# A change to a kernel

A Trainium2 kernel in raw Bass. Each change is traced through the code before it is run; then its result is given, and at the end why.

## The inputs

From the reference program:

~~~python
D_MODEL = 1024
BATCH = 1
SEQ = 512
DEPTH = 1
CHUNK = 64
Q_BLOCK = 128
MEM_LEN = 256
SB_HEADS = 8
SB_HEAD_DIM = 64
SB_W = SB_HEADS * SB_HEAD_DIM
RET_HEADS = 8
RET_QK_DIM = 64
RET_V_DIM = 128
RET_QK_W = RET_HEADS * RET_QK_DIM
RET_V_W = RET_HEADS * RET_V_DIM
ROPE_BASE = 10000.0
IN_SPLITS = (SB_W, SB_W, SB_W, RET_QK_W, RET_QK_W, RET_V_W, RET_V_W, D_MODEL, D_MODEL)
IN_W = sum(IN_SPLITS)
X_HEADS = 4
X_HEAD_DIM = D_MODEL // X_HEADS
N_EXPERTS = 32
TOP_K = 4
D_FF = D_MODEL
SWIGLU_LIMIT = 7.0
SWIGLU_ALPHA = 1.702
EXPERT_BLOCK = 128
NORM_EPS = 1e-5
kernel_name = "hybrid_stickbreak_retention_xattn_moe"
_drawn_inputs = setup_inputs
def setup_inputs(seed: int = 0) -> dict:
    key = jax.random.key(seed)
    ks = jax.random.split(key, 20)
    f32 = jnp.float32
    def w(k, shape, fan_in):
        return jax.random.normal(k, shape, f32) * fan_in ** -0.5
    def gain(k, shape):
        return 1.0 + 0.02 * jax.random.normal(k, shape, f32)
    L = DEPTH
    return {
        "x": jax.random.normal(ks[0], (BATCH, SEQ, D_MODEL), f32),
        "mem": jax.random.normal(ks[1], (BATCH, MEM_LEN, D_MODEL), f32),
        "g_mix": gain(ks[2], (L, D_MODEL)),
        "w_in": w(ks[3], (L, D_MODEL, IN_W), D_MODEL),
        "w_sb_o": w(ks[4], (L, SB_W, D_MODEL), SB_W),
        "w_ret_o": w(ks[5], (L, RET_V_W, D_MODEL), RET_V_W),
        "w_mix_out": w(ks[6], (L, D_MODEL, D_MODEL), D_MODEL),
        "g_xattn": gain(ks[7], (L, D_MODEL)),
        "g_mem": gain(ks[8], (L, D_MODEL)),
        "w_cq": w(ks[9], (L, D_MODEL, D_MODEL), D_MODEL),
        "w_ckv": w(ks[10], (L, D_MODEL, 2 * D_MODEL), D_MODEL),
        "w_co": w(ks[11], (L, D_MODEL, D_MODEL), D_MODEL),
        "g_moe": gain(ks[12], (L, D_MODEL)),
        "w_router": w(ks[13], (L, D_MODEL, N_EXPERTS), D_MODEL),
        "b_router": 0.01 * jax.random.normal(ks[14], (L, N_EXPERTS), f32),
        "w_exp_in": w(ks[15], (L, N_EXPERTS, D_MODEL, 2 * D_FF), D_MODEL),
        "b_exp_in": 0.01 * jax.random.normal(ks[16], (L, N_EXPERTS, 2 * D_FF), f32),
        "w_exp_out": w(ks[17], (L, N_EXPERTS, D_FF, D_MODEL), D_FF),
        "b_exp_out": 0.01 * jax.random.normal(ks[18], (L, N_EXPERTS, D_MODEL), f32),
        "g_final": gain(ks[19], (D_MODEL,)),
    }
def setup_inputs(seed=0):
    import zlib
    import numpy as np
    out = dict(_drawn_inputs(seed))
    spreads = {}
    factors = {'g_xattn': 3.022,
     'g_mem': 4.384,
     'b_exp_in': 37.054,
     'b_exp_out': 42.805,
     'g_final': 8.027,
     'g_moe': 5.034,
     'b_router': 7.202}
    for name, (base, spread) in spreads.items():
        noise = np.random.default_rng([zlib.crc32(name.encode()), seed]).standard_normal(out[name].shape)
        drawn = base * np.exp(spread * noise) if base else spread * noise
        out[name] = __import__('jax').numpy.asarray(drawn.astype(out[name].dtype))
    for name, factor in factors.items():
        out[name] = (out[name] * factor).astype(out[name].dtype)
    return out
~~~

## The kernel

This version passes the check below. Parts that the changes do not touch are left out, as marked.

~~~python
import itertools
from contextlib import ExitStack
import numpy as np
import concourse.bass as bass
from concourse import mybir
ALU = mybir.AluOpType
ACT = mybir.ActivationFunctionType
F32 = mybir.dt.float32
F32R = mybir.dt.float32r
BF16 = mybir.dt.bfloat16
U32 = mybir.dt.uint32
AX = mybir.AxisListType
P = 128
T = 512
TT = T // P
# ... lines 16 to 22 left out
NE = 32
# ... lines 24 to 29 left out
GR = 3
CAP = 32 * GR
SMALL = 15
BIG = NE - SMALL
CYCLE = (3, 2)
# ... lines 35 to 38 left out
OVER = (T * TOPK - 1) // CAP
# ... lines 40 to 51 left out
SILU_MAX = float(np.float32(ALPHA * LIMIT / (1.0 + np.exp(-ALPHA * LIMIT))))
# ... lines 53 to 68 left out
def groups(p):
    return GR if p < 2 else CYCLE[p % 2]
# ... lines 71 to 95 left out
class Joined:
    def __init__(self, first, rest, n):
        self.first, self.rest, self.n = first, rest, n
    def __getitem__(self, at):
        p, k, cut = at
        return (self.first if k < self.n else self.rest)[p, k, cut]
# ... lines 102 to 122 left out
def layer_kernel(nc, x, mem, w_in, w_sb_o, w_ret_o, w_mix_out, w_cq, w_ckv, w_co,
                 g_moe, w_router, b_router, w_exp_in, b_exp_in, w_exp_out, b_exp_out, g_final, gains,
                 c_mats, c_rot, c_dec, c_tok, out):
    slabs, DENSE, outs_total = lay_slabs()
    assert DENSE % RAW == 0
    DP = 2 * DENSE
    with ExitStack() as ctx:
        def sb(name, shape, dt=F32):
            return ctx.enter_context(nc.sbuf_tensor(name, shape, dt))
        def sem(name):
            return ctx.enter_context(nc.semaphore(name))
        dense = ExitStack()
        def early(name, shape, dt=F32):
# ... lines 136 to 142 stand in the diff
        ps = ctx.enter_context(nc.psum_tensor("ps", [P, 8, 512], F32))
        op2 = early("op2", [P, 4096], F32R)
        raw = early("raw", [P, RAW, CH])
        wh = early("wh", [P, SPL, PC], F32R)
        wl = early("wl", [P, SPL, PC], F32R)
        oph = early("oph", [P, KT * T], F32R)
        opl = early("opl", [P, KT * T], F32R)
        acts = early("acts", [P, 3072], F32R)
        bias = early("bias", [P, BC], F32R)
        bsel = early("bsel", [P, P], F32R)
        dense.close()
        ring = sb("ring", [P, EC, CH])
        moe = sb("moe", [P, 5120 + 4 * CH])
        bias_f = moe[:, 8192:8192 + 3 * D]
        bias_b = sb("bias_b", [P, 2 * D + D], BF16)
        sel_c = sb("sel_c", [P, 3, 32], BF16)
# ... lines 159 to 200 left out
        before, ones, iota, exp_rows = (mats2[:, n, :] for n in range(4))
# ... lines 202 to 205 left out
        logit_t = spare[:, 256:768]
        ss_more = xmax
        at = 12928
        names = {}
        for name, n in (("top", 32), ("topi", 32), ("idxf", 16), ("gate", 16), ("gsum", 4), ("grec", 4), ("nmax", 4),
                        ("oh", 512), ("sel", 128), ("slot", 128), ("cnt", 32), ("slots", TT * NC), ("brt", 32), ("tabi", 32),
                        ("nov", 1), ("tokf", 2 * TT), ("key", 32), ("ord", 32), ("shift", 32),
                        ("dense", TT * NE), ("parts", 3 * TT * NE // 2)):
            names[name] = w_(at, n)
            at += n
        assert at <= 15104
        square = (logit_t, names["oh"], names["slots"][:, 0:512])
        w_rt = spare[:, 0:256].rearrange("p (k n) -> p k n", k=KT)
        top = names["top"].rearrange("p (t n) -> p t n", t=TT)
        topi = names["topi"].bitcast(U32).rearrange("p (t n) -> p t n", t=TT)
# ... lines 221 to 235 stand in the diff
        sel = names["sel"].rearrange("p (t e) -> p t e", t=TT)
        slot = names["slot"].rearrange("p (t e) -> p t e", t=TT)
        slots = names["slots"].rearrange("p (t c) -> p t c", t=TT)
        table = names["tabi"][0:1, :].bitcast(U32)
        order = names["ord"][0:1, :].bitcast(U32)
        n_over = names["nov"][0:1, :].bitcast(U32)
        larger = moe[:, 1792:1792 + NE * NE].rearrange("p (e f) -> p e f", e=NE)
        holder = moe[0:1, 2816:2816 + NE * NE].rearrange("p (e f) -> p e f", e=NE)
        place = moe[:, 3840:3840 + NE]
        order_f = moe[0:1, 3904:3904 + NE]
        OB = (BLK - 1) * NE
        ov_ex, ov_pos, ov_c = (names["oh"][0:1, OB * n:OB * n + OB] for n in range(3))
# ... lines 248 to 253 left out
        tok_row, tok_acc = ([buf[0:1, at + CAP * b:at + CAP * b + CAP].bitcast(U32) for b in range(2)]
                            for buf, at in ((moe, 768), (spare, 960)))
        y_cols = spare[:, 0:GR * 256]
        def act_t(g):
            return m_(3328, g * 256).rearrange("p (h j s n) -> p h j s n", h=2, j=g, s=4)
        glu_s = m_(1792, GR * 256).rearrange("p (j a n) -> p j a n", j=GR, a=2)
        act_n = m_(2560, GR * 256).rearrange("p (j a n) -> p j a n", j=GR, a=2)
        y_sb = m_(4096, GR * 256).rearrange("p (j n) -> p j n", j=GR)
        pick = m_(4864, TT * CAP // 2).bitcast(BF16).rearrange("p (t n) -> p t n", t=TT)
        pick_f = m_(4096, TT * CAP).rearrange("p (t n) -> p t n", t=TT)
# ... lines 264 to 315 left out
        bias_turn, at_made, at_kept, y_kept, order_ready = (
            sem(n) for n in ("bias_turn", "at_made", "at_kept", "y_kept", "order_ready"))
        f_last = sem("f_last")
        yt_made, yt_kept, acc_done, acc_pool, acc_step, acc_zero, row_kept = (
            sem(n) for n in ("yt_made", "yt_kept", "acc_done", "acc_pool", "acc_step", "acc_zero", "row_kept"))
        rows_saved, back_done, over_used = (sem(n) for n in ("rows_saved", "back_done", "over_used"))
        found_out, spread_done, now_ready = (sem(n) for n in ("found_out", "spread_done", "now_ready"))
# ... lines 323 to 345 left out
        def expert_chunk(e, c):
            if c < W1:
                return w_exp_in[0, bass.ds(e, 1), c * P:(c + 1) * P, :].rearrange("o p n -> p (o n)")
            q = c - W1
            return w_exp_out[0, bass.ds(e, 1), 2 * P * q:2 * P * q + 2 * P, :].rearrange("o (p a) n -> p (o a n)", a=2)
# ... lines 351 to 390 left out
        def load_some(engine, row, at):
            return nc.values_load_multi_w_load_instructions(
                row[:, bass.ds(at, 8)], engines=[engine], min_val=0, max_val=T - 1,
                skip_runtime_bounds_check_because="the row is clamped to the last token when it is written")[1]
        def pool_copies(n):
            return sum(2 * groups(k) for k in range(1, n + 1))
        def add_columns(engine, add, row, g, lo, hi, wait=None):
            columns = y_cols[:, 0:g * 256].rearrange("p (h j s n) -> p s h j n", h=2, j=g, s=4)
            for s in range(lo, hi, 8):
                for i, token in enumerate(load_tokens(engine, row, s)):
                    if wait is not None and s + i:
                        wait(s + i)
                    at = acc_t[:, :, bass.ds(token, 1)].rearrange("p (s h) n -> p s h n", h=2)
                    j, n = divmod(s + i, 32)
                    ins = add(at, at, columns[:, :, :, j, n:n + 1], ALU.add)
# ... lines 406 to 410 left out
        def _(sp):
# ... lines 412 to 436 left out
            def expert_at(n):
                return sp.value_load(order[0:1, bass.ds(n, 1)], min_val=0, max_val=NE - 1)
# ... lines 439 to 471 left out
            with sp.If(n > 0):
                with sp.Fori(0, OVER) as j:
                    with sp.If(j < n):
                        b = sp.value_load(table[0:1, bass.ds(j, 1)], min_val=0, max_val=OB - 1)
# ... lines 476 to 486 left out
        def _(pool):
            pool.dma_start(ident, c_mats[0]).then_inc(in_mats, 16)
# ... lines 489 to 511 left out
            for r in range(3):
                rows = slice(32 * r, 32 * r + 32)
                pool.dma_start(bias_f[rows, 0:2 * D], b_exp_in[0]).then_inc(in_bias, 16)
                pool.dma_start(bias_f[rows, 2 * D:3 * D], b_exp_out[0]).then_inc(in_bias, 16)
# ... lines 516 to 538 left out
            def expert_at(n):
                return pool.value_load(order[0:1, bass.ds(n, 1)], min_val=0, max_val=NE - 1)
            def bias_of(dst, e):
                nc.gpsimd.tensor_copy(dst, exp_rows[0:96, bass.ds(e, 1)].to_broadcast([96, 32])).then_inc(sel_ready, 1)
            def bias_on(old, e=None):
                bias_of(sel_old, old)
# ... lines 545 to 547 left out
            def copy_part(b, g):
                with pool.Fori(2 * g, 4 * g) as eight:
                    for i, token in enumerate(load_some(mybir.EngineType.Pool, tok_row[b], eight * 8)):
                        ins = nc.gpsimd.tensor_copy(x_t(g, b)[:, :, bass.ds(eight * 8 + i, 1)], h_cols[:, :, bass.ds(token, 1)])
                    ins.then_inc(x_pool, 1)
            def add_rows(n, g, b, first=None):
                pool.wait_ge(row_kept, n + 1)
# ... lines 555 to 557 left out
                pool.sem_inc(bias_turn, 1)
                columns = y_cols[:, 0:g * 256].rearrange("p (h j s n) -> p s h j n", h=2, j=g, s=4)
                first = 32 * g - 32 if first is None else first
                for j in range(first // 32, g):
                    with pool.Fori(max(first - 32 * j, 0) // 8, 4) as eight:
                        for i, token in enumerate(load_some(mybir.EngineType.Pool, tok_acc[b], eight * 8 + 32 * j)):
                            at = acc_t[:, :, bass.ds(token, 1)].rearrange("p (s h) n -> p s h n", h=2)
                            ins = nc.gpsimd.tensor_tensor(at, at, columns[:, :, :, j, bass.ds(eight * 8 + i, 1)], ALU.add)
                        ins.then_inc(acc_pool, 1)
            pool.wait_ge(row_ready, 2)
            copy_part(1, groups(1))
            pool.wait_ge(order_ready, 1)
            def step(p, i, old, e):
                pool.wait_ge(sel_used, p + 1)
                pool.sem_inc(bias_turn, 1)
                bias_on(old, e)
                pool.wait_ge(row_ready, p + 3)
                pool.sem_inc(bias_turn, 1)
# ... lines 576 to 578 left out
            add_rows(0, groups(0), 0)
            step(2, 0, expert_at(2), expert_at(3))
            add_rows(1, groups(1), 1)
# ... lines 582 to 593 left out
            add_rows(NE - 2, CYCLE[0], 0, CAP // 2)
# ... lines 595 to 598 left out
            with pool.If(n > 0):
                with pool.Fori(0, OVER) as j:
                    with pool.If(j < n):
                        b = pool.value_load(table[0:1, bass.ds(j, 1)], min_val=0, max_val=OB - 1)
# ... lines 603 to 606 left out
                        pool.sem_inc(bias_turn, 1)
                        copy_part(0, GR)
        @block.scalar
        def _(act):
# ... lines 611 to 643 left out
            def operand_hi(dst, n0, tiles, cols, gain=None, first_tr=0, first=0, banks=(4, 5, 6, 7)):
                for k in range(first, tiles):
# ... lines 646 to 828 left out
            def copy_part(b, g):
                with act.Fori(0, 2 * g) as eight:
                    for i, token in enumerate(load_some(mybir.EngineType.Activation, tok_row[b], eight * 8)):
                        ins = nc.scalar.activation(x_t(g, b)[:, :, bass.ds(eight * 8 + i, 1)], h_cols[:, :, bass.ds(token, 1)], ACT.Copy)
                    ins.then_inc(x_act, 1)
            def y_cols_keep(n, g, over=False):
# ... lines 835 to 838 left out
                act.sem_inc(bias_turn, 1)
                nc.scalar.activation(y_cols[:, 0:g * 256].rearrange("p (h n) -> p h n", h=2), ps[:, 6:8, 0:g * P], ACT.Copy).then_inc(yt_kept, 1)
            def gate_silu(n, g, first=False):
                act.wait_ge(lin_ready, n + 1)
                if not first:
# ... lines 844 to 850 left out
            def y_evict(n, g, down_end):
                act.wait_ge(now_ready, n + 1)
                act.wait_ge(w_used, down_end)
                for j in range(g):
                    a = j % 2 * 256
                    ins = nc.scalar.activation(y_sb[:, j, :], ps[:, 4 + j // 2, a:a + 256], ACT.Copy, scale=gate_now[:, j:j + 1])
                ins.then_inc(y_kept, 1)
            for k in range(KT):
                act.wait_ge(xt_made, k // 4 + 1)
                nc.scalar.activation(x_t(groups(0), 0)[:, k, :], ps[:, 6 + k // 4, k % 4 * CAP:(k % 4 + 1) * CAP], ACT.Copy,
                                     scale=g_moe_c[:, k:k + 1]).then_inc(xt_kept, 1)
            act.wait_ge(row_ready, 2)
            copy_part(1, groups(1))
            gate_silu(0, groups(0), first=True)
            act_keep(0, groups(0))
            act.wait_ge(row_ready, 3)
            copy_part(0, CYCLE[0])
            gate_silu(1, groups(1))
            y_evict(0, groups(0), DOWNS)
            act_keep(1, groups(1))
            y_cols_keep(0, groups(0))
            act.wait_ge(row_ready, 4)
            copy_part(1, CYCLE[1])
            def step(p, i, before, more=True):
# ... lines 875 to 877 left out
                if more:
                    y_cols_keep(p - 1, before)
                    act.wait_ge(row_ready, p + 3)
                    act.sem_inc(bias_turn, 1)
# ... lines 882 to 892 left out
            step(2, 0, groups(1))
# ... lines 894 to 899 left out
            def last_square(t, more=0):
                rows = o_sb[:, t, :] if more else ps[:, 2 * t:2 * t + 2, :].rearrange("p a n -> p (a n)")
                nc.scalar.activation(m_(0, D), rows, ACT.Square,
# ... lines 903 to 911 left out
            with act.If(n > 0):
                act.preload_act_table_set("silu_and_others")
                with act.Fori(0, OVER) as j:
                    with act.If(j < n):
                        act.wait_ge(row_ready, j + (NE + 1))
                        act.sem_inc(bias_turn, 1)
                        copy_part(0, GR)
                        gate_silu(j + NE, GR)
                        act_keep(j + NE, GR)
                        y_evict(j + (NE - 1), GR, j * EC + (LAST + EC))
                        y_cols_keep(j + (NE - 1), GR, over=True)
# ... lines 923 to 927 left out
        def _(dve):
# ... lines 929 to 955 left out
            def operand_lo(dst, hi, n0, tiles, cols, gain=None, first=0, banks=(4, 5, 6, 7)):
                for k in range(first, tiles):
# ... lines 958 to 1017 left out
            def decayed(h):
# ... lines 1019 to 1021 left out
                for kb in range(4):
# ... lines 1023 to 1027 left out
                    for b in range(2, n // P):
                        ins = nc.vector.scalar_tensor_tensor(
                            scores[:, h % 2, OFFA[kb] + b * P:OFFA[kb] + b * P + P], ps[:, 4 + kb, b * P:b * P + P],
                            float(np.exp(LOG_DECAY[h] * P * (b - 1))), decay[:, h % 2, P:2 * P], ALU.mult, ALU.mult)
# ... lines 1032 to 1060 left out
            def bias_rest(part):
                rows = slice(0, 64 - 32 * part)
                dve.wait_ge(b_hi, part + 1)
                nc.vector.tensor_tensor(bias_f[rows, :], bias_f[rows, :], bias_b[rows, :], ALU.subtract).then_inc(b_lo, 1)
# ... lines 1065 to 1135 left out
                    v = res[:, t, n * 512:(n + 1) * 512]
                    return nc.vector.tensor_tensor(v, ps[:, t, :], v, ALU.add)
                take(f"co{n}", add_res)
            dve.wait_ge(n_sq, 18)
            chain(nc.vector.tensor_tensor(ss, ss, ss_more, ALU.add))
            chain.wait()
            chain(nc.vector.tensor_scalar(rstd, ss, 1.0 / D, EPS, ALU.mult, ALU.add))
            chain.wait()
            nc.vector.reciprocal(rstd, rstd).then_inc(n_inv, 1)
            dve.wait_ge(n_sqrt, 7)
            dve.wait_ge(in_moe, 48)
            for t in range(TT):
# ... lines 1148 to 1156 stand in the diff
                chain(nc.vector.scalar_tensor_tensor(logit[:, t, :], ps[:, 1, t * NE:(t + 1) * NE], rstd[:, t:t + 1],
                                                     names["brt"], ALU.mult, ALU.add))
            chain.wait()
            for t in range(TT):
                chain(nc.vector.max(top[:, t, :], logit[:, t, :]))
            chain.wait()
            nc.vector.tensor_scalar(names["nmax"].rearrange("p (t o) -> p t o", o=1), top[:, :, 0:1], -1.0, None,
                                    ALU.mult).then_inc(route_done, 1)
            for t in range(TT):
                chain(nc.vector.max_index(topi[:, t, :], top[:, t, :], logit[:, t, :]))
            chain.wait()
            chain(nc.vector.tensor_copy(idxf, topi[:, :, 0:TOPK]))
            chain.wait()
            iota_b = iota[:, 0:NE].unsqueeze(1).unsqueeze(1).to_broadcast([P, TT, TOPK, NE])
            chain(nc.vector.tensor_tensor(oh, iota_b, idxf.unsqueeze(3).to_broadcast([P, TT, TOPK, NE]), ALU.is_equal))
# ... lines 1172 to 1183 left out
            def choose(c, g):
                nc.vector.tensor_tensor(pick[:, :, 0:32 * g], iota[:, 0:32 * g].unsqueeze(1).to_broadcast([P, TT, 32 * g]),
                                        slots[:, :, bass.ds(c, 1)].to_broadcast([P, TT, 32 * g]), ALU.is_equal).then_inc(pick_ready, 1)
            def expert_at(n):
                return dve.value_load(order[0:1, bass.ds(n, 1)], min_val=0, max_val=NE - 1)
            nc.vector.tensor_tensor(pick_f, iota[:, 0:CAP].unsqueeze(1).to_broadcast([P, TT, CAP]),
                                    slots[:, :, 0:1].to_broadcast([P, TT, CAP]), ALU.is_equal).then_inc(pick_ready, 1)
# ... lines 1191 to 1195 left out
            chain(nc.vector.scalar_tensor_tensor(unselected, sel, 0.0, unselected, ALU.is_equal, ALU.mult))
# ... lines 1197 to 1206 left out
            chain(nc.vector.tensor_tensor(oh2, oh, gate.unsqueeze(3).to_broadcast([P, TT, TOPK, NE]), ALU.mult))
            chain.wait()
            chain(nc.vector.tensor_reduce(gate_te, oh2.rearrange("p t k e -> p t e k"), AX.X, ALU.add))
            chain.wait()
            chain(nc.vector.tensor_copy(gate_parts[:, 0], gate_te))
            chain.wait()
            chain(nc.vector.tensor_tensor(gate_rest, gate_te, gate_parts[:, 0], ALU.subtract))
            chain.wait()
            chain(nc.vector.tensor_copy(gate_parts[:, 1], gate_rest))
            chain.wait()
            chain(nc.vector.tensor_tensor(gate_rest, gate_rest, gate_parts[:, 1], ALU.subtract))
            chain.wait()
# ... lines 1219 to 1248 stand in the diff
                dve.wait_ge(acc_done, n)
                dve.wait_ge(acc_pool, n * 4)
                dve.sem_inc(bias_turn, 1)
                columns = y_cols[:, 0:g * 256].rearrange("p (h j s n) -> p s h j n", h=2, j=g, s=4)
                last = (32 * g - 32 if last is None else last) - 8
                for j in range(last // 32 + 1):
                    if last > 32 * j:
                        with dve.Fori(0, min(last - 32 * j, 32) // 8) as eight:
                            for i, token in enumerate(load_some(mybir.EngineType.DVE, tok_acc[b], eight * 8 + 32 * j)):
                                at = acc_t[:, :, bass.ds(token, 1)].rearrange("p (s h) n -> p s h n", h=2)
                                nc.vector.tensor_tensor(at, at, columns[:, :, :, j, bass.ds(eight * 8 + i, 1)], ALU.add)
                add_columns(mybir.EngineType.DVE, nc.vector.tensor_tensor, tok_acc[b], g, last, last + 8).then_inc(acc_done, 1)
            key, shift = names["key"], names["shift"]
            chain(nc.vector.scalar_tensor_tensor(key, names["cnt"], float(NE), iota[:, 0:NE], ALU.mult, ALU.subtract))
            chain.wait()
            for e in range(2):
                chain(nc.vector.tensor_scalar(key[:, e:e + 1], key[:, e:e + 1], float((4 - 2 * e) * T * NE), None, ALU.add))
# ... lines 1266 to 1270 left out
            index(0, groups(0), 0, first=True)
            choose_with(1, 1, groups(1))
            chain.wait()
            chain(nc.vector.tensor_tensor(holder, iota[0:1, 0:NE].unsqueeze(2).to_broadcast([1, NE, NE]),
                                          place[0:1, :].unsqueeze(1).to_broadcast([1, NE, NE]), ALU.is_equal))
# ... lines 1276 to 1286 left out
            chain(nc.vector.tensor_scalar(shift, place, float(BIG), float(CAP - LOW), ALU.is_ge, ALU.mult))
# ... lines 1288 to 1290 left out
            for j in range(1, BLK):
                chain(nc.vector.tensor_scalar(slots[:, :, j * NE:(j + 1) * NE], slot, -1.0 - CAP * j, None, ALU.add))
            chain.wait()
            index(1, groups(1), 1)
            third = expert_at(2)
            choose_with(third, third, CYCLE[0])
            def overflow():
# ... lines 1298 to 1300 left out
                for j in range(BLK - 1):
                    chain(nc.vector.tensor_scalar(ov_ex[:, j * NE:(j + 1) * NE], cnt[0:1, :], float(CAP * (j + 1)), None, ALU.is_gt))
# ... lines 1303 to 1305 left out
                chain(nc.vector.tensor_scalar(ov_c[:, P:OB], iota[0:1, 0:OB - P], float(P), None, ALU.add))
# ... lines 1307 to 1310 left out
                for a, b in ((0, 6), (6, 12), (12, 18), (18, OVER)):
                    ov_eq = spare[0:1, 0:(b - a) * OB].rearrange("p (i c) -> p i c", i=b - a)
                    shape = [1, b - a, OB]
                    chain(nc.vector.tensor_tensor(ov_eq, ov_pos.unsqueeze(1).to_broadcast(shape),
                                                  ov_tab[:, a:b].unsqueeze(2).to_broadcast(shape), ALU.is_equal))
# ... lines 1316 to 1323 left out
            def swiglu(n, g, up_end, first=False):
                dve.wait_ge(w_used, up_end)
                if not first:
# ... lines 1327 to 1332 left out
            swiglu(0, groups(0), UP0, first=True)
            keep_row(0, groups(0), 0)
            index(2, CYCLE[0], 0, rows=1)
# ... lines 1336 to 1338 left out
            swiglu(1, groups(1), EC + UPS)
            keep_row(1, groups(1), 1)
            index(3, CYCLE[1], 1, rows=2)
            fifth = expert_at(4)
            choose_with(fifth, fifth, CYCLE[0])
            now(0, groups(0))
            def turn(p, i, done, g):
                add_rows(p - 2, done, i)
                swiglu(p, CYCLE[i], p * EC + UPS)
                keep_row(p, CYCLE[i], i, p - 1)
                index(p + 2, CYCLE[i], i, rows=p + 1)
# ... lines 1350 to 1352 left out
            turn(2, 0, groups(0), groups(1))
            turn(3, 1, groups(1), CYCLE[0])
            with dve.Fori(2, CYCLES - 1) as m:
                for i in range(2):
                    turn(m * 2 + i, i, CYCLE[i], CYCLE[1 - i])
            turn(NE - 4, 0, CYCLE[0], CYCLE[1])
            add_rows(NE - 5, CYCLE[1], 1)
            swiglu(NE - 3, CYCLE[1], (NE - 3) * EC + UPS)
            keep_row(NE - 3, CYCLE[1], 1, NE - 4)
            index(NE - 1, CYCLE[1], 1, rows=NE - 2)
            now(NE - 4, CYCLE[0], NE - 4)
            last = expert_at(NE - 1)
            for h in range(2):
                ins = nc.vector.tensor_tensor(pick_l[:, :, h, :], pick[:, :, 0:LOW], gate_te[:, :, bass.ds(last, 1)].to_broadcast([P, TT, LOW]),
                                              ALU.mult)
# ... lines 1368 to 1377 stand in the diff
            n = dve.value_load(n_over, min_val=0, max_val=OVER)
            def last_rstd(t, more=0):
                dve.wait_ge(n_sq, 19 + t + more)
                chain(nc.vector.tensor_scalar(rstd[:, t:t + 1], ss[:, t:t + 1], 1.0 / D, EPS, ALU.mult, ALU.add))
                chain.wait()
                nc.vector.reciprocal(rstd[:, t:t + 1], rstd[:, t:t + 1]).then_inc(n_inv, 1)
            def last_norm(t, more=0):
                dve.wait_ge(n_sqrt, 8 + t + more)
                rows = o_sb[:, t, :] if more else ps[:, 2 * t:2 * t + 2, :].rearrange("p a n -> p (a n)")
                nc.vector.scalar_tensor_tensor(o_sb[:, t, :], rows, rstd[:, t:t + 1], g_fin_b,
                                               ALU.mult, ALU.mult).then_inc(f_last, 1)
            dve.wait_ge(in_gfin, 16)
# ... lines 1390 to 1394 left out
            with dve.If(n > 0):
# ... lines 1396 to 1400 left out
                with dve.Fori(0, OVER) as j:
                    with dve.If(j < n):
                        b = dve.value_load(table[0:1, bass.ds(j, 1)], min_val=0, max_val=OB - 1)
                        choose_with(b + NE, b % NE, GR)
                        index(j + NE, GR, 0)
                        now(j + (NE - 1), GR, j + NE)
                        swiglu(j + NE, GR, j * EC + (LAST + W1))
# ... lines 1408 to 1410 left out
                        dve.sem_inc(bias_turn, 1)
                        add_columns(mybir.EngineType.DVE, nc.vector.tensor_tensor, tok_row[0], GR, 0, CAP,
                                    lambda s, j=j: dve.wait_ge(acc_step, j * (CAP - 1) + s)).then_inc(acc_done, 1)
# ... lines 1414 to 1422 left out
        def _(pe):
# ... lines 1424 to 1427 left out
            def project(name, oh_, ol_, ready=None, meanwhile={}, free={}):
                s = slabs[name]
                for c in range(2 * s.chunks):
# ... lines 1431 to 1433 left out
                    for t in range(s.tiles):
# ... lines 1435 to 1439 left out
                        for a in range(2):
# ... lines 1441 to 1443 left out
                            first, last = k == 0, k == 4 * s.chunks - 1
                            o = ps[:, t, 0:s.cols]
                            cut = slice(t * P, (t + 1) * P)
                            if s.kind == "T":
                                ins = three(o, w_h[:, a, cut], w_l[:, a, cut], oh_[:, k, :], ol_[:, k, :], first, last)
                            else:
                                ins = three(o, oh_[:, k, cut], ol_[:, k, cut], w_h[:, a, :], w_l[:, a, :], first, last)
# ... lines 1451 to 1456 left out
            def transposes(src, tiles, n0, ks=range(KT)):
                for k in ks:
                    if n0 + k >= 4:
                        pe.wait_ge(op_lo, n0 + k - 3)
                    for t in range(tiles):
                        ins = nc.tensor.transpose(ps[:, 4 + k % 4, t * P:(t + 1) * P], src[:, t, k * P:(k + 1) * P], ident)
                    ins.then_inc(tr_done, 1)
            pe.wait_ge(in_mats, 16)
            for t in range(TT):
                pe.wait_ge(n_xs, t + 1)
                for k in range(KT):
                    ins = nc.tensor.transpose(ps[:, X_BANK[k], t * P:(t + 1) * P], x_nat[:, t, k * P:(k + 1) * P], ident)
# ... lines 1469 to 1502 left out
            def less_soft(u):
                p, kb = UNITS[u]
                pe.wait_ge(soft_lo, u + 1)
                for hh in range(2):
                    for b in range(3, kb - 1, -1):
                        n = T - P * b
                        for part in soft_parts(hh, b):
                            ins = nc.tensor.matmul(ps[:, 2 * (u % RING) + hh, P * (b - kb):P * (b - kb) + n],
                                                   neg_from_r if b == kb else neg_ones_r, part, start=False, stop=True,
                                                   skip_group_check=True)
                ins.then_inc(zc_done, 1)
            def pair_out(u):
# ... lines 1515 to 1521 left out
                for hh in range(2):
                    a = p * P + 64 * hh
                    ins = nc.tensor.matmul(ps[64 * hh:64 * hh + 64, 6, kb * P:T], v_sb[:, kb, a:a + 64], wts[:, u % RING, hh, 0:n],
                                           start=(kb == 3), stop=(kb == 0), tile_position=(0, 64 * hh), skip_group_check=True)
# ... lines 1526 to 1596 left out
            for u in range(XH * TT + 5):
# ... lines 1598 to 1605 left out
                if 2 <= u < XH * TT + 2:
# ... lines 1607 to 1610 left out
                    for m in range(MT):
                        ins = nc.tensor.transpose(ps[:, 4 + v % 2, m * P:(m + 1) * P], prob[:, v % 4, m * P:(m + 1) * P], ident)
# ... lines 1613 to 1616 left out
            def router_transposes(half):
                for t in range(TT):
                    pe.wait_ge(tile_out["dve"], slabs[f"co{half}"].out0 + t + 1)
                    for k in range(4 * half, 4 * half + 4):
                        ins = nc.tensor.transpose(ps[:, ROUTER_BANK[k], t * P:(t + 1) * P], res[:, t, k * P:(k + 1) * P], ident)
                        if t == TT - 1:
                            ins.then_inc(ht_done, 1)
            def router_product(half):
                if half == 0:
                    pe.wait_ge(rt_ready, 1)
                for k in range(4 * half, 4 * half + 4):
                    pe.wait_ge(ht_out, 4 if half == 0 else k + 1)
                    j = NE * (k % 4)
                    ins = nc.tensor.matmul(ps[j:j + NE, 4, :], w_rt[:, k, :], acc_t[:, k, :], start=(k < 4),
                                           stop=(k >= 4), tile_position=(0, j), skip_group_check=True)
# ... lines 1632 to 1642 left out
            def column_turn(k):
                for t in range(TT):
                    ins = nc.tensor.transpose(ps[:, COLUMN_BANK[k], t * P:(t + 1) * P], h_nat[:, t, k * P:(k + 1) * P], ident)
# ... lines 1646 to 1649 left out
            pe.wait_ge(rank_in, 1)
            for t in range(TT):
                for b in range(t + 1):
                    nc.tensor.matmul(ps[:, 2, t * NE:(t + 1) * NE], before_b if b == t else ones_b, sel_b[:, b, :],
                                     start=(b == 0), stop=(b == t))
            for b in range(TT):
                ins = nc.tensor.matmul(ps[:, 1, 0:NE], ones_b, sel_b[:, b, :], start=(b == 0), stop=(b == TT - 1))
            ins.then_inc(rank_done, 1)
            def index(n, g, first=False):
                pe.wait_ge(pick_ready, n + 2)
                if not first:
                    pe.wait_ge(found_out, n)
# ... lines 1662 to 1682 stand in the diff
                pe.wait_ge(y_kept, ys)
                for h in range(2):
                    for j in range(g):
                        ins = nc.tensor.transpose(ps[:, 6 + h, j * P:(j + 1) * P], y_sb[:, j, h * P:(h + 1) * P], ident)
                ins.then_inc(yt_made, 1)
            def back_turn(t, ks=range(KT)):
                for k in ks:
                    ins = nc.tensor.matmul(ps[:, 2 * t + k // 4, k % 4 * P:(k % 4 + 1) * P], acc_t[:, k, t * P:(t + 1) * P], ident,
                                           start=(k % 4 == 0), stop=True, skip_group_check=True)
                return ins
            def act_turn(n, g, columns=None):
                pe.wait_ge(act_ready, n + 1)
# ... lines 1695 to 1699 left out
                for h in range(2):
                    for j in range(g):
                        ins = nc.tensor.transpose(ps[:, 6 + h, j * P:(j + 1) * P], act_n[:, j, h, :], ident)
# ... lines 1703 to 1711 left out
            def up(n, g, sel, first=False, over=None, between={}):
                if not first:
                    pe.wait_ge(x_act, pool_copies(n) if over is None else over * (2 * GR) + (pool_copies(NE - 1) + 2 * GR))
                    pe.wait_ge(x_pool, pool_copies(n) if over is None else over * (2 * GR) + (pool_copies(NE - 1) + 2 * GR))
# ... lines 1716 to 1718 left out
                for j in range(g):
                    for s in range(4):
                        ins = nc.tensor.matmul(ps[32 * s:32 * s + 32, j, :], sel_now, b_in[:, s, :, :], start=True, stop=False,
                                               tile_position=(0, 32 * s), skip_group_check=True)
                if first:
                    ins.then_inc(sel_used, 1)
                xt = x_t(g, 0 if over is not None else n % 2)
                for k in range(KT):
                    if first:
                        pe.wait_ge(xt_kept, k + 1)
                    w = chunk_in(None if over is not None else up_chunk(n, k), over, k).rearrange("p (g s n) -> p s g n", g=2, s=4)
                    for j in range(g):
                        for s in range(4):
                            ins = nc.tensor.matmul(ps[32 * s:32 * s + 32, j, :], xt[:, k, 32 * j:32 * j + 32], w[:, s, :, :],
                                                   start=False, stop=(k == KT - 1), tile_position=(0, 32 * s), skip_group_check=True)
# ... lines 1734 to 1738 left out
            def down(n, g, sel, first=False, over=None):
                pe.wait_ge(at_kept, n + 1)
                if not first:
                    pe.wait_ge(y_kept, n)
                pe.wait_ge(sel_ready, sel)
                for j in range(g):
                    for s in range(4):
                        ins = nc.tensor.matmul(y_bank(s, j), sel_old, b_out[:, s, :], start=(j % 2 == 0), stop=False,
                                               tile_position=(0, 32 * s), skip_group_check=True)
                ins.then_inc(sel_used, 1)
                at = act_t(g)
                for q in range(W2):
                    w = chunk_in(None if over is not None else down_chunk(n, q), over, W1 + q).rearrange("p (a s n) -> p a s n", a=2, s=4)
                    for a in range(2):
                        for j in range(g):
                            for s in range(4):
                                ins = nc.tensor.matmul(y_bank(s, j), at[:, a, j, q, :], w[:, a, s, :], start=False,
                                                       stop=(q == W2 - 1 and a == 1), tile_position=(0, 32 * s),
                                                       skip_group_check=True)
                    ins.then_inc(w_used, 1)
            def last_down(between={}):
# ... lines 1760 to 1763 left out
                for h in range(2):
                    for j in range(2):
                        ins = nc.tensor.matmul(bank(h, j), sel_last, bias_b[0:96, 2 * D + 512 * h:2 * D + 512 * h + 512], start=True,
                                               stop=False, tile_position=(0, 64 * h + 32 * j), skip_group_check=True)
                ins.then_inc(sel_used, 1)
                at = act_t(2)
                for q in range(W2):
                    w = chunk_in(down_chunk(NE - 1, q)).rearrange("p (a h n) -> p a h n", a=2, h=2)
                    for a in range(2):
                        for h in range(2):
                            for j in range(2):
                                ins = nc.tensor.matmul(bank(h, j), at[:, a, j, q, :], w[:, a, h, :], start=False,
                                                       stop=(q == W2 - 1 and a == 1), tile_position=(0, 64 * h + 32 * j),
                                                       skip_group_check=True)
# ... lines 1778 to 1780 left out
            def gates_turn():
# ... lines 1782 to 1784 left out
                for t in range(TT):
                    ins = nc.tensor.transpose(ps[:, 2, t * P:(t + 1) * P], pick_l[:, t, :, :].rearrange("p h n -> p (h n)"), ident)
                ins.then_inc(gl_made, 1)
            def own_rows(t):
                for h in range(2):
                    rows = slice(64 * h, 64 * h + 64)
                    ins = nc.tensor.matmul(ps[:, 2 * t + h, :], gate_l[rows, t * P:(t + 1) * P], y_last[rows, :],
                                           start=False, stop=True, skip_group_check=True)
                return ins
            def tile_back(t):
# ... lines 1795 to 1797 left out
                elif t == 1:
# ... lines 1799 to 1801 left out
                    pe.wait_ge(now_ready, NE - 1)
# ... lines 1803 to 1807 left out
                column_turn(k)
            pe.wait_ge(pick_ready, 1)
            for k in range(KT):
                for t in range(TT):
                    ins = nc.tensor.matmul(ps[:, 6 + k // 4, k % 4 * CAP:(k % 4 + 1) * CAP], h_nat[:, t, k * P:(k + 1) * P], pick_f[:, t, :],
                                           start=(t == 0), stop=(t == TT - 1))
                if k % 4 == 3:
                    ins.then_inc(xt_made, 1)
            pe.wait_ge(b_hi, 3)
            pe.wait_ge(ht_out, 2 * KT)
            pe.wait_ge(tok_ready, 1)
            up(0, groups(0), 1, first=True, between={0: lambda: index(0, groups(0), first=True), 3: lambda: index(1, groups(1))})
            index(2, CYCLE[0])
            act_turn(0, groups(0))
            up(1, groups(1), 3)
            spread(0, groups(0), 0, 3, 0)
            index(3, CYCLE[1])
            down(0, groups(0), 2, first=True)
            act_turn(1, groups(1), 0)
            def step(p, i, old, older, b, to_index=True):
                up(p, CYCLE[i], p * 2 + 1, between={0: lambda: y_turn(p - 2, older, p, p - 1)})
                spread(p - 1, old, p - 1, p + 2, b)
                if to_index:
                    index(p + 2, CYCLE[i])
                down(p - 1, old, p * 2)
                act_turn(p, CYCLE[i], p - 1)
            for p in range(2, NE - 2):
# ... lines 1835 to 1841 stand in the diff
                pe.wait_ge(yt_kept, NE - 2)
                y_turn(NE - 2, CYCLE[0], NE - 1, NE - 1)
            up(NE - 1, CYCLE[1], 2 * NE - 1, between={0: rows_turn})
            tile_back(1)
            act_turn(NE - 1, CYCLE[1], NE - 1)
            tile_back(0)
            last_down({0: lambda: tile_back(2)})
            back_turn(TT - 1, range(KT // 2))
            pe.wait_ge(y_kept, NE)
            for t in range(TT):
                if t == TT - 1:
                    back_turn(t, range(KT // 2, KT))
                own_rows(t).then_inc(own_done, 1)
            pe.wait_ge(route_done, 2)
            n = pe.value_load(n_over, min_val=0, max_val=OVER)
            with pe.If(n > 0):
                pe.wait_ge(rows_saved, TT)
# ... lines 1859 to 1865 stand in the diff
                        y_turn(j + (NE - 1), GR, j + (NE + 1), j + (NE + 1))
                pe.wait_ge(acc_done, n + (NE - 1))
                for t in range(TT):
                    back_turn(t).then_inc(back_done, 1)
V_PIECES = (0, 1, 2, 3, 4, 5, 6)
V_DONE = (0, 2, 4, 6)
R_PIECES = (7, 9, 10, 12, 14, 16, 17, 18)
R_DONE = (9, 12, 16, 18)
SPLIT_AT = {1: (5, 6), 7: (6, 7), 8: (7, 8), 10: (8, 9), 12: (9, 10), 18: (10, 13)}
OFF = {3: 0, 2: 128, 1: 384, 0: 768}
OFFA = {0: 0, 1: 512, 2: 896, 3: 1152}
X_BANK = (4, 5, 0, 1, 2, 3, 6, 7)
# ... lines 1878 to 1903 left out
~~~

## The check

Each version is built for the chip and then run in the instruction-level simulator with its race detector on. The run must end, and the outputs must be finite and agree with the reference within bounds. A version can fail by a data race, a semaphore race, a deadlock, NaN or inf, wrong values, a read of memory that it has not written, or a refusal by the build. The simulator fills memory that was never written with NaN and refuses most reads of bytes that still belong to an earlier tile. The race detector takes semaphore waits and drains, with what follows from them, as order. Queue order serves between TensorE's matmuls and transposes, except in the row-tile case below; on another engine it does not order a compute instruction's write after an earlier compute instruction's read, whatever the distance. It also counts as data races, when nothing orders them, two engines on one PSUM bank and 32-partition quadrant, reads included; two matmuls from different row tiles of one tiling mode into one bank and quadrant; and two Pool instructions in which different Q7 cores both read or both write the same 16 partitions, the cores being counted from each operand's start partition. A wait on an engine's compute instruction covers its earlier compute instructions. Most reads of SBUF or PSUM bytes last written under another tensor's name are refused, padding included.

## Change 1, to the kernel above

~~~diff
--- before.py
+++ after.py
@@ -136,7 +136,7 @@
             return dense.enter_context(nc.sbuf_tensor(name, shape, dt))
         ident = sb("ident", [P, P])[:, :]
         small = sb("small", [P, 100])
-        spare = sb("spare", [P, 12 * CAP + 40])
+        spare = sb("spare", [P, 12 * CAP + 32])
         with nc.sbuf_tensor("wend", [P, 4, PC], F32R) as wend_:
             wend = wend_
         work = sb("work", [P, 15360])
@@ -221,15 +221,16 @@
         idxf = names["idxf"].rearrange("p (t n) -> p t n", t=TT)
         gate = names["gate"].rearrange("p (t n) -> p t n", t=TT)
         at = 12 * CAP
-        for name, n in (("column", 3 * TT), ("found", 2 * 3 * 2), ("gate_now", GR), ("tokv", TT)):
+        for name, n in (("column", 4 * TT), ("parts_of", 1), ("gate_now", GR), ("tokv", TT)):
             names[name] = spare[:, at:at + n]
             at += n
         gate_te = names["dense"].rearrange("p (t e) -> p t e", t=TT)
         gate_parts = names["parts"].bitcast(BF16).rearrange("p (c t e) -> p c t e", c=3, t=TT)
         gate_rest = moe[:, 2304:2304 + TT * NE].rearrange("p (t e) -> p t e", t=TT)
         unselected = moe[:, 2432:2432 + TT * NE].rearrange("p (t e) -> p t e", t=TT)
-        column = names["column"].bitcast(BF16).rearrange("p (t c v) -> p t c v", t=TT, v=2)
-        found = names["found"][0:CAP, :].rearrange("p (b r v) -> p b r v", b=2, v=2)
+        column = names["column"].bitcast(BF16).rearrange("p (t c v) -> p t c v", t=TT, c=2)
+        parts_of = names["parts_of"]
+        found, found_old = (spare[32:35, at:at + 2 * CAP].rearrange("p (b n) -> p b n", b=2) for at in (768, 960))
         gate_now = names["gate_now"]
         oh = names["oh"].rearrange("p (t k e) -> p t k e", t=TT, k=TOPK)
         oh2 = moe[:, 1792:2304].rearrange("p (t k e) -> p t k e", t=TT, k=TOPK)
@@ -1148,9 +1149,9 @@
                 nc.vector.tensor_scalar(h_nat[:, t, :], res[:, t, :], rstd[:, t:t + 1], None, ALU.mult).then_inc(nat_ready, 1)
             tok_f = names["tokf"].rearrange("p (t c) -> p t c", t=TT)
             tok_v = names["tokv"].rearrange("p (t o) -> p t o", o=1)
-            nc.vector.memset(found, 0.0)
-            nc.vector.memset(column[:, :, 2, 0], 0.0)
-            nc.vector.tensor_copy(column[:, :, 0:2, 0], tok_f)
+            nc.vector.memset(column[:, :, 1, 2], 0.0)
+            nc.vector.tensor_scalar(parts_of, ident[:, 32:33], 0.0, None, ALU.is_equal)
+            nc.vector.tensor_copy(column[:, :, :, 0], tok_f)
             chain(nc.vector.scalar_tensor_tensor(tok_v, tok_f[:, :, 0:1], 2.0 * T + 1.0, tok_f[:, :, 1:2], ALU.add, ALU.add))
             dve.wait_ge(lg_done, 1)
             for t in range(TT):
@@ -1219,30 +1220,29 @@
             chain(nc.vector.tensor_copy(gate_parts[:, 2], gate_rest))
             chain.wait()
             def choose_with(c, e, g):
-                nc.vector.tensor_copy(column[:, :, :, 1:2], gate_parts[:, :, :, bass.ds(e, 1)].rearrange("p c t o -> p t c o"))
+                nc.vector.tensor_copy(column[:, :, :, 1:2], gate_parts[:, 0:2, :, bass.ds(e, 1)].rearrange("p c t o -> p t c o"))
+                nc.vector.tensor_copy(column[:, :, 0, 2:3], gate_parts[:, 2, :, bass.ds(e, 1)])
                 choose(c, g)
             choose_with(0, 0, groups(0))
             def index(n, g, b, first=False, rows=None):
                 dve.wait_ge(idx_done, n + 1)
                 if rows is not None:
                     dve.wait_ge(row_kept, rows)
-                nc.vector.tensor_scalar(tok_row[b][:, 0:32 * g], ps[0:1, 3, 64:64 + 32 * g], float(2 * T), float(T - 1),
+                nc.vector.tensor_scalar(tok_row[b][:, 0:32 * g], ps[32:33, 3, 64:64 + 32 * g], float(2 * T), float(T - 1),
                                         ALU.add, ALU.min).then_inc(row_ready, 1)
-                if not first:
-                    dve.wait_ge(found_out, n)
-                    nc.vector.tensor_copy(found[:, b, 0:2, :], found[:, 1 - b, 1:3, :])
-                nc.vector.tensor_copy(found[0:32 * g, b, 2, :], ps[0:32 * g, 3, 0:2]).then_inc(found_out, 1)
+                nc.vector.tensor_copy(found[:, b, 0:32 * g], ps[32:35, 3, 64:64 + 32 * g]).then_inc(found_out, 1)
             def keep_row(n, g, b, added=None):
                 dve.wait_ge(row_ready, n + 1)
                 if added is not None:
                     dve.wait_ge(acc_pool, added * 4)
-                nc.vector.tensor_copy(tok_acc[b][:, 0:32 * g], tok_row[b][:, 0:32 * g]).then_inc(row_kept, 1)
+                nc.vector.tensor_copy(tok_acc[b][:, 0:32 * g], tok_row[b][:, 0:32 * g])
+                dve.wait_ge(found_out, n + 1)
+                nc.vector.tensor_copy(found_old[:, b, 0:32 * g], found[:, b, 0:32 * g]).then_inc(row_kept, 1)
             def now(n, g, used=None):
                 dve.wait_ge(spread_done, n + 1)
                 if used is not None:
                     dve.wait_ge(y_kept, used)
-                spread = ps[:, 3, 8:8 + 2 * g].rearrange("p (j v) -> p j v", v=2)
-                nc.vector.tensor_copy(gate_now[:, 0:g], spread[:, :, 1]).then_inc(now_ready, 1)
+                nc.vector.tensor_copy(gate_now[:, 0:g], ps[:, 3, 8:8 + g]).then_inc(now_ready, 1)
             def add_rows(n, g, b, last=None):
                 dve.wait_ge(row_kept, n + 1)
                 dve.wait_ge(yt_kept, n + 1)
@@ -1368,10 +1368,10 @@
             ins.then_inc(pickl_ready, 1)
             add_rows(NE - 4, CYCLE[0], 0)
             swiglu(NE - 2, CYCLE[0], (NE - 2) * EC + UPS)
+            keep_row(NE - 2, CYCLE[0], 0, NE - 3)
             now(NE - 3, CYCLE[1], NE - 3)
             now(NE - 2, CYCLE[0], NE - 2)
             add_rows(NE - 3, CYCLE[1], 1)
-            keep_row(NE - 2, CYCLE[0], 0, NE - 3)
             add_rows(NE - 2, CYCLE[0], 0, CAP // 2)
             swiglu(NE - 1, CYCLE[1], DP + up_chunk(NE - 1, W1))
             dve.wait_ge(route_done, 2)
@@ -1662,21 +1662,22 @@
                     pe.wait_ge(row_ready, n)
                 for t in range(TT):
                     for c in range(2):
-                        nc.tensor.matmul(ps[0:1, 3, 64:64 + 32 * g], column[:, t, c, 0:1], pick[:, t, 0:32 * g],
-                                         start=(t == 0 and c == 0), stop=(t == TT - 1 and c == 1), skip_group_check=True)
-                for t in range(TT):
-                    for c in range(3):
-                        ins = nc.tensor.matmul(ps[0:32 * g, 3, 0:2], pick[:, t, 0:32 * g], column[:, t, c, :],
-                                               start=(t == 0 and c == 0), stop=(t == TT - 1 and c == 2))
+                        ins = nc.tensor.matmul(ps[32:35, 3, 64:64 + 32 * g], column[:, t, c, 0:3], pick[:, t, 0:32 * g],
+                                               start=(t == 0 and c == 0), stop=(t == TT - 1 and c == 1), tile_position=(0, 32),
+                                               skip_group_check=True)
                 ins.then_inc(idx_done, 1)
-            def spread(n, g, nows, founds, b, r=0):
+            def spread(n, g, nows, founds, b, fresh=False):
                 pe.wait_ge(found_out, founds)
+                if not fresh:
+                    pe.wait_ge(row_kept, n + 1)
                 pe.wait_ge(now_ready, nows)
+                if fresh:
+                    pe.sem_inc(bias_turn, 1)
+                gates = (found if fresh else found_old)[:, b, :]
                 for j in range(g):
                     for s in range(4):
-                        ins = nc.tensor.matmul(ps[32 * s:32 * s + 32, 3, 8 + 2 * j:10 + 2 * j], ident[0:32 * g, 32 * j:32 * j + 32],
-                                               found[0:32 * g, b, r, :], start=True, stop=True, tile_position=(0, 32 * s),
-                                               skip_group_check=True)
+                        ins = nc.tensor.matmul(ps[32 * s:32 * s + 32, 3, 8 + j:9 + j], gates[:, 32 * j:32 * j + 32], parts_of[32:35, :],
+                                               start=True, stop=True, tile_position=(32, 32 * s), skip_group_check=True)
                 ins.then_inc(spread_done, 1)
             def y_turn(n, g, ats, ys):
                 pe.wait_ge(at_kept, ats)
@@ -1835,7 +1836,7 @@
                 step(p, p % 2, groups(p - 1), groups(p - 2), (p + 1) % 2)
             step(NE - 2, 0, groups(NE - 3), groups(NE - 4), (NE - 1) % 2, to_index=False)
             gates_turn()
-            spread(NE - 2, CYCLE[0], NE - 2, NE, 1, 1)
+            spread(NE - 2, CYCLE[0], NE - 2, NE, 0)
             y_turn(NE - 3, CYCLE[1], NE - 1, NE - 2)
             down(NE - 2, CYCLE[0], 2 * NE - 2)
             def rows_turn():
@@ -1859,7 +1860,7 @@
                 with pe.Fori(0, OVER) as j:
                     with pe.If(j < n):
                         index(j + NE, GR)
-                        spread(j + NE, GR, j + (NE - 1), j + (NE + 1), 0, 2)
+                        spread(j + NE, GR, j + (NE - 1), j + (NE + 1), 0, True)
                         up(j + NE, GR, j * 2 + (2 * NE + 1), over=j)
                         act_turn(j + NE, GR, j + (NE - 1))
                         down(j + NE, GR, j * 2 + (2 * NE + 2), over=j)
~~~

### Trace

1. Hunks in order.
 - `spare` goes from 12*CAP+40 to 12*CAP+32 words.
 - Names: `column` is 16 words, viewed as t=4, c=2, v=4 in bf16. `parts_of` is new. `found` and `found_old` are views of `spare[32:35]` at 768 and 960.
 - Setup: the memset of `found` goes; zeros go to `column[:, :, 1, 2]`; `parts_of` comes from `ident`.
 - `choose_with`, `index`, `keep_row` and `now` on DVE change; `index` uses rows 32:35 of bank 3. `keep_row` also fills `found_old`.
 - Tail: `keep_row(NE - 2, ...)` moves before two `now` calls.
 - PE: one group in `index`, `spread` with K=3 at row tile 32, and a wait on `row_kept`.
 - The two later `spread` calls change their arguments.

2. Do the names fit? CAP=96, so 12*CAP=1152. The tail holds 16+1+3+4=24 words, ending at 1176 of 1184. `found` is 768..959 and `found_old` is 960..1151, both on partitions 32 to 34. `y_cols` is `spare[:, 0:GR * 256]`, ending at 768. `tok_acc` is at 960 but on partition 0, and `ov_eq` takes at most 6*160=960 words of partition 0, taking BLK as 6. These byte sets are disjoint. Lines 248 to 253 are left out and could name other users of `spare`; the other printed ones, `logit_t` and `w_rt`, stay below column 768.

3. Is every read byte of `column` written? The matmul reads v=0:3. v=0 comes from `tok_f` for both c. v=1 comes from `gate_parts[:, 0:2, ...]`, and v=2 from part 2 for c=0 and the memset for c=1. v=3 is never read. The two copies have shapes [P,4,2,1] and [P,4,1], matching their sources. Both precede `choose`, whose `pick_ready` PE waits for.

4. Is the arithmetic the same? Row 32 of the output is the sum over t and c of the token parts. Row 33 is gate part 0 plus part 1, and row 34 is part 2. `parts_of` is `ident[:, 32:33] == 0`, so partition 32 holds 0 and partitions 33 and 34 hold 1. `spread` therefore gives 0*token + row 33 + row 34, the full gate. The token row is finite, so the zero product is harmless. `gates[:, 32j:32j+32]` transposed is [32,3] against [3,1]: one column per j at 8+j, which `now` reads as `8:8 + g`.

5. Are the operands legal? `index` has K=128 and M=3, with output at partition 32 and `tile_position=(0, 32)`; these agree, and N is at most 96. `spread` has both operands starting at partition 32 with `tile_position=(32, 32 * s)`, again matching. Its operands are plain F32. DVE reads `ps[32:33]` and writes partition 0 of `tok_row`; that is one input, so the two-quadrant hang of the Trainium skill's VectorE page, which needs two SBUF inputs, cannot arise. `ident` was loaded by DMA, and DVE comes here after results of PE transposes that follow `in_mats`.

6. Does bank 3 suffer from bits or row tiles? Each `spread` matmul starts its own column; the zero region covers bits, not data, as the Trainium skill's PSUM page states. The `index` group of eight matmuls runs with no `spread` inside it. All `spread` matmuls use the same row tile, while `index` uses the full 128 rows, which is another tiling mode; the check's row-tile clause concerns one mode.

7. Can DVE read bank 3 while PE writes it? `spread(p-1)` waits `found_out` p+2, so `index` reads 0 to p+1 are over, and `now_ready` p-1, so `now(p-2)` is over. `index(p+2)` then writes, and DVE reads it before `now(p-1)`, since `index(3, ...)` stands before `now(0, ...)`. The next PE write to the bank is the next `spread`, after its waits. For p=1 the values are 3 and 0; for p=2 they are 4 and 1. In the tail, `spread(30)` waits `found_out` 32 and `now_ready` 30. No overlap follows.

8. Who orders `found`? `index(n)` writes `found[n%2]`, `keep_row(n)` waits `found_out` n+1 and copies it. `index(p+2, rows=p+1)` waits `row_kept` p+1, which is `keep_row(p)`. First trips: rows=1 for index 2, rows=2 for index 3. Last: index 31 waits 30, covering `keep_row(29)`. The write after read on DVE is thus held by a semaphore.

9. Who orders `found_old`? `spread(n)` waits `row_kept` n+1. The overwrite is `keep_row(n+2)`, behind `swiglu(n+2)`, which waits on `w_used` for `up(n+2)`. PE issues `spread(n)` in step n+1, before `up(n+2)`, and a wait covers earlier instructions. Buffers agree: `spread(0)` uses 0, step p uses (p+1)%2, and `spread(30)` uses 0, where `keep_row(NE - 2, CYCLE[0], 0, ...)` writes.

10. Does the new wait or the moved call deadlock? `spread(0)` needs `keep_row(0)`, which follows `swiglu(0)` and so only `up(0)`. `spread(p-1)` needs `keep_row(p-1)`, which wants `acc_pool` 4(p-2), so Pool's `add_rows(p-3)`; its `y_turn(p-3)` runs in step p-1, earlier on PE. In the tail, `spread(30)` wants `row_kept` 31. `keep_row(30)` now runs right after `swiglu(30)` and wants `acc_pool` 116, so Pool's `add_rows(28)`. Its columns come from `y_turn(28)` inside `up(30)`, and from `y_evict(28)`, after `now(28)`, which DVE issues before `add_rows(28)`. Nothing there needs `now(29)`. Then `now(29)` lets `spread(30)` pass, and `now(30)` follows. With `keep_row` at its old place behind `now(30)` there would have been a cycle; the move removes it. Lines 555 to 557 and 582 to 593 of Pool are left out.

11. Is the moved write of `tok_acc[0]` safe? Its readers are the 28th adds. Pool's are covered by `acc_pool` 116. DVE's own follow the same sequence as `turn(p)`: `add_rows(p - 2)`, `swiglu(p)`, `keep_row(p, ..., p - 1)`. The reads are register loads whose values address adds already issued, and `acc_pool` 116 means that Pool has followed DVE's part as far as the hidden Pool waits say. `add_rows(30)` waits `row_kept` 31, so its rows are the new ones.

12. Overflow: `index(32+j)` writes `found[0]`. DVE has already waited `row_kept` 31 in `add_rows(NE - 2)`, so the last copy is over. `spread` with `fresh` waits `found_out` j+33 and reads `found[0]`; the next `index` waits `idx_done`, posted after that `spread`. The `now` read ends before the next PE `index`, because `y_turn` waits `y_kept`, which follows `now_ready`. The added `pe.sem_inc(bias_turn, 1)` meets no printed wait on that semaphore. Spread counts are 31+j+1=32+j, equal to n+1 for n=31+j.

13. Weighing: no printed line gives a fault. The riskiest new access is PE reading `found_old` while DVE prepares the one two steps later, closed by `pe.wait_ge(row_kept, n + 1)` and by `w_used` inside `swiglu`. What remains open is unseen users of `spare` columns 768 to 1151 and the left-out Pool waits. The forecast is a pass.

Verdict before the run: it passes the check (chance of passing: 80 in 100).

### Result

The version passed the check.

## Why change 1 passed

A near version failed with a data race:

~~~text
PsumBankConflict: PSUM bank conflict (core 0): PE WRITE(ps) and the earlier DVE READ(ps) both use PSUM bank 3, partitions 32-63, and nothing orders them: the earlier instruction is DVE instruction #641 and engine PE is only synchronized with DVE instructions through #639.
Prior Instruction I-6962 : DVE TensorCopy out=[dt.float32@spare_set+38656:[[1184, 3], [1, 96]]] in=[dt.float32@ps_set+132672:[[4096, 3], [1, 96]]]  update:S[found_out]++1
[cut]
~~~

From that version to this one:

~~~diff
--- before.py
+++ after.py
@@ -1667,6 +1667,8 @@
                                                skip_group_check=True)
                 ins.then_inc(idx_done, 1)
-            def spread(n, g, nows, rows, b, fresh=False):
-                pe.wait_ge(found_out if fresh else row_kept, rows)
+            def spread(n, g, nows, founds, b, fresh=False):
+                pe.wait_ge(found_out, founds)
+                if not fresh:
+                    pe.wait_ge(row_kept, n + 1)
                 pe.wait_ge(now_ready, nows)
                 if fresh:
@@ -1820,5 +1822,5 @@
             act_turn(0, groups(0))
             up(1, groups(1), 3)
-            spread(0, groups(0), 0, 1, 0)
+            spread(0, groups(0), 0, 3, 0)
             index(3, CYCLE[1])
             down(0, groups(0), 2, first=True)
@@ -1826,5 +1828,5 @@
             def step(p, i, old, older, b, to_index=True):
                 up(p, CYCLE[i], p * 2 + 1, between={0: lambda: y_turn(p - 2, older, p, p - 1)})
-                spread(p - 1, old, p - 1, p, b)
+                spread(p - 1, old, p - 1, p + 2, b)
                 if to_index:
                     index(p + 2, CYCLE[i])
@@ -1835,5 +1837,5 @@
             step(NE - 2, 0, groups(NE - 3), groups(NE - 4), (NE - 1) % 2, to_index=False)
             gates_turn()
-            spread(NE - 2, CYCLE[0], NE - 2, NE - 1, 0)
+            spread(NE - 2, CYCLE[0], NE - 2, NE, 0)
             y_turn(NE - 3, CYCLE[1], NE - 1, NE - 2)
             down(NE - 2, CYCLE[0], 2 * NE - 2)
~~~

The easiest place to break is `spread`'s write into PSUM bank 3 while DVE still reads the group that `index` left there. The line that keeps it right is `pe.wait_ge(found_out, founds)`, with `spread(0, groups(0), 0, 3, 0)` at first and p + 2 in `step`. DVE posts `found_out` on the copy from `ps[32:35, 3, 64:64 + 32 * g]`, so 3 means that reads 0 to 2 are over.

The near version waited on `row_kept` in place of `found_out`, with 1 at the first call. That covers `keep_row(0, groups(0), 0)`, after which DVE issues `index(2, CYCLE[0], 0, rows=1)`: a `tensor_scalar`, then the copy. The message fits: the copy is #641, 96 columns wide, updates `found_out`, and PE is synchronized only through #639. So the pair is likely `index(2)`'s copy and `spread(0)`'s write to partitions 32-63.

The deciding rule is stated by the check and the message: two engines on one bank and 32-partition quadrant need an order. The Trainium skill's PSUM page supports it, calling this `PSUM_COLLISION` on silicon. The `row_kept` wait states the order on `found_old`, but the other waits already imply it: `found_out` p + 2 comes from `index(p + 1)`, which itself waits for `row_kept` p, and before `spread(30)` the `now_ready` 30 comes from `now(29)`, which DVE issues after `keep_row(30)`. A chip run is not run.

The trace in hindsight. The forecast was right. Step 7 decided it: `found_out` p+2 means that reads 0 to p+1 are over, giving 3 for p=1 and 4 for p=2; `spread(30)` waits for 32, which is every read before the overflow. The near version shows that dropping this wait makes the race. Steps 8 and 9 cover the SBUF buffers; step 13's chosen riskiest access, `found_old`, is closed by `w_used` against the overwrite, with `row_kept` for the write before the read, though the near run tested bank 3 instead.

Recounted: 1152+24=1176 of 1184, 4*29=116, and 31+j+1=32+j all hold. One sentence of step 2 is too wide: `found`, `found_old` and the tail are disjoint from the other sets, but `ov_eq` and `y_cols` overlap on partition 0, as they did before the change. 

Steps 2, 10 and 11 rested partly on left-out lines, and step 2 took BLK as 6. The pass settles, for the simulator, the doubts about unseen users of `spare` and the hidden Pool waits.

To carry over. When a wait on one semaphore is swapped for, or joined by, a wait on a copy's completion, count which PSUM reads each value covers: a wait that covers the SBUF copy need not cover a later read of the same bank and quadrant by that engine.
